# A change to a kernel

A Trainium2 kernel in raw Bass. Each change is traced through the code before it is run; then its result is given, and at the end why.

## The inputs

From the reference program:

~~~python
D_MODEL = 1024
BATCH = 1
SEQ = 256
DEPTH = 2
DEC_BATCH = 8
DEC_SEQ = 4
PAST_LEN = 2048
PAGE_SIZE = 128
N_MIXERS = 2
N_CONV_LAYERS = (DEPTH + N_MIXERS - 1) // N_MIXERS
N_RET_LAYERS = DEPTH // N_MIXERS
CONV_DIM = D_MODEL
CONV_WIDTH = 3
RET_HEADS = 4
RET_DK = D_MODEL // RET_HEADS
RET_DV = 2 * RET_DK
RET_CHUNK = 128
ROPE_BASE = 10000.0
N_MEM = 256
XA_HEADS = 4
XA_DIM = D_MODEL // XA_HEADS
XA_WIDTH = XA_HEADS * XA_DIM
N_GROUPS = 4
EXPERTS_PER_GROUP = 8
N_EXPERTS = N_GROUPS * EXPERTS_PER_GROUP
TOP_K_IN_GROUP = 2
EXPERT_FF = 256
EPS = 1e-6
CONV_MIX_W = 3 * CONV_DIM
CONV_IN = CONV_MIX_W + XA_WIDTH
CONV_OUT_IN = CONV_DIM + XA_WIDTH
RET_MIX_W = 2 * RET_HEADS * RET_DK + 2 * RET_HEADS * RET_DV
RET_IN = RET_MIX_W + XA_WIDTH
RET_OUT_IN = RET_HEADS * RET_DV + XA_WIDTH
kernel_name = 'hybrid_conv_retention_hmoe_step'
_drawn_inputs = setup_inputs
def setup_inputs(seed: int = 0) -> dict:
    key = jax.random.key(seed)
    ks = jax.random.split(key, 24)
    f32 = jnp.float32
    def nrm(k, shape, scale):
        return jax.random.normal(k, shape, f32) * scale
    return {
        'x_prompt': nrm(ks[0], (BATCH, SEQ, D_MODEL), 1.0),
        'x_sample': nrm(ks[1], (DEC_BATCH, DEC_SEQ, D_MODEL), 1.0),
        'state_conv': nrm(ks[2], (N_CONV_LAYERS, DEC_BATCH, CONV_WIDTH - 1, CONV_DIM), 1.0),
        'state_ret': nrm(ks[3], (N_RET_LAYERS, DEC_BATCH, RET_HEADS, RET_DK, RET_DV), 0.25),
        'cache_mem_k': nrm(ks[4], (DEPTH, DEC_BATCH, N_MEM, XA_HEADS, XA_DIM), 1.0),
        'cache_mem_v': nrm(ks[5], (DEPTH, DEC_BATCH, N_MEM, XA_HEADS, XA_DIM), 1.0),
        'mem_prompt': nrm(ks[6], (BATCH, N_MEM, D_MODEL), 1.0),
        'norm_mix': 1.0 + nrm(ks[7], (DEPTH, D_MODEL), 0.02),
        'norm_ffn': 1.0 + nrm(ks[8], (DEPTH, D_MODEL), 0.02),
        'mem_norm': 1.0 + nrm(ks[9], (DEPTH, D_MODEL), 0.02),
        'w_mem_kv': nrm(ks[10], (DEPTH, D_MODEL, 2 * XA_WIDTH), D_MODEL ** -0.5),
        'conv_w_in': nrm(ks[11], (N_CONV_LAYERS, D_MODEL, CONV_IN), D_MODEL ** -0.5),
        'conv_w': nrm(ks[12], (N_CONV_LAYERS, CONV_WIDTH, CONV_DIM), CONV_WIDTH ** -0.5),
        'conv_w_out': nrm(ks[13], (N_CONV_LAYERS, CONV_OUT_IN, D_MODEL), CONV_OUT_IN ** -0.5),
        'ret_w_in': nrm(ks[14], (N_RET_LAYERS, D_MODEL, RET_IN), D_MODEL ** -0.5),
        'ret_gn': 1.0 + nrm(ks[15], (N_RET_LAYERS, RET_HEADS * RET_DV), 0.02),
        'ret_w_out': nrm(ks[16], (N_RET_LAYERS, RET_OUT_IN, D_MODEL), RET_OUT_IN ** -0.5),
        'moe_w_group': nrm(ks[17], (DEPTH, D_MODEL, N_GROUPS), D_MODEL ** -0.5),
        'moe_w_router': nrm(ks[18], (DEPTH, D_MODEL, N_EXPERTS), D_MODEL ** -0.5),
        'moe_w_gate_up': nrm(ks[19], (DEPTH, N_EXPERTS, D_MODEL, 2 * EXPERT_FF), D_MODEL ** -0.5),
        'moe_w_down': nrm(ks[20], (DEPTH, N_EXPERTS, EXPERT_FF, D_MODEL), EXPERT_FF ** -0.5),
        'final_norm': 1.0 + nrm(ks[21], (D_MODEL,), 0.02),
    }
def setup_inputs(seed=0):
    import zlib
    import numpy as np
    out = dict(_drawn_inputs(seed))
    spreads = {}
    factors = {'mem_norm': 2.768, 'ret_gn': 3.099, 'final_norm': 2.752}
    for name, (base, spread) in spreads.items():
        noise = np.random.default_rng([zlib.crc32(name.encode()), seed]).standard_normal(out[name].shape)
        drawn = base * np.exp(spread * noise) if base else spread * noise
        out[name] = __import__('jax').numpy.asarray(drawn.astype(out[name].dtype))
    for name, factor in factors.items():
        out[name] = (out[name] * factor).astype(out[name].dtype)
    return out
~~~

## The kernel

This version passes the check below. Parts that the changes do not touch are left out, as marked.

~~~python
from contextlib import ExitStack
import numpy as np
import concourse.bass as bass
from concourse import mybir
F32 = mybir.dt.float32
I32 = mybir.dt.int32
U32 = mybir.dt.uint32
ALU = mybir.AluOpType
ACT = mybir.ActivationFunctionType
AX = mybir.AxisListType
P = 128
D = 1024
KD = D // P
TP, NB, NS = 256, 8, 4
TD = NB * NS
T = TP + TD
PAST = 2048
NM = 256
# ... lines 19 to 23 left out
EPS = 1e-6
SLOT = 4096
R = 7
SPILL = 6
CAP = 32
PASSES = -(-T // CAP)
PK = 4
PACKS = NE // PK
# ... lines 32 to 55 left out
AT = {name: n for n, name in enumerate(RING)}
SPILL_AT = {("dn", (l, PACKS - 1, 1)): l for l in range(2)}
# ... lines 58 to 64 stand in the diff
        at += w
# ... lines 66 to 72 stand in the diff
        at += w
    return out, at
CC, NCC = constant_columns()
PC, NPC = parameter_columns()
def build(nc, a):
    with ExitStack() as ctx:
# ... lines 79 to 81 left out
        def S(name):
            if name not in sems:
                sems[name] = ctx.enter_context(nc.semaphore(name))
            return sems[name]
        ring = sb("ring", R * SLOT)
        cst = sb("cst", NCC)
        par = sb("par", NPC)
        xT_ = sb("xT", KD * T)
        hT_ = sb("hT", KD * T)
        small = sb("small", 96)
        arena = sb("arena", 20992)
        bank = [ctx.enter_context(nc.psum_tensor(f"bank{i}", [P, 512], F32)) for i in range(8)]
        def C(name, rows=P):
            o, w = CC[name]
            return cst[0:rows, o:o + w]
        def G(name):
            o, w = PC[name]
            return par[:, o:o + w]
        def ar(off, n):
            return arena[:, off:off + n]
        def v3(ap, k):
            return ap.rearrange("p (k t) -> p k t", k=k)
        HM1, KTO, VO, SQO, CATO, PHO, QMO = 0, 2048, 4096, 6144, 8448, 15360, 18688
        xT, hT = v3(xT_[:, :], KD), v3(hT_[:, :], KD)
        hm1 = v3(ar(HM1, KD * NM), KD)
        KT = v3(ar(KTO, 2048), 8)
        V = v3(ar(VO, 2048), 2)
        sq = v3(ar(SQO, KD * T), KD)
# ... lines 110 to 115 stand in the diff
        qm_diag = qm.rearrange("p h (b x) -> p h b x", x=TD + NS)[:, :, :, 0:NS]
        c_sb = [ar(SQO + 288 * i, T) for i in range(2)]
        full = [ar(SQO + 576 + 306 * i, 306) for i in range(2)]
        yc = [ar(SQO + 1188 + 288 * i, T) for i in range(2)]
        stc = v3(ar(PHO + 2304, 128), 8)
        cvp = v3(ar(PHO + 2432, 16), 8)
        cvs = v3(ar(PHO + 2448, 128), 8)
# ... lines 123 to 126 left out
        qTh, kTh = v3(ar(PHO, 576), 2), v3(ar(PHO + 576, 576), 2)
        vtok = v3(ar(PHO + 2304, 1024), 2)
        s1, on = v3(ar(HM1, 1024), 2), v3(ar(HM1 + 1024, 1024), 2)
        ktail, ST = v3(ar(SQO, 512), 2), ar(SQO + 512, 384)
        rot = ar(SQO + 896, 288)
# ... lines 132 to 137 left out
        idle = small[0:1, 62:63]
        nrm = ar(PHO + 2752, 576)
        ms, rstd = nrm[:, 0:288], nrm[:, 288:576]
# ... lines 141 to 176 left out
        def slot(s):
            return ring[:, s * SLOT:(s + 1) * SLOT]
        def landed(eng, name):
            n = AT[name]
            eng.wait_ge(S(f"landed{n % R}"), 16 * (n // R + 1))
            return slot(n % R)
        def beside(name):
            half = SLOT // 2
            o = (CATO + 2048, KTO, CATO + 2048)
            kind = EXTRA[name]
            if kind == 3:
                return hT_[:, 0:half], ar(HM1, half)
            return ar(o[kind], half), ar(o[kind] + half, half)
# ... lines 190 to 195 left out
                [bank[b][:, 0:T] for b in (4, 5, 4, 5)]
# ... lines 197 to 203 stand in the diff
            k, c = name
            if k in ("gu", "dn"):
                l, i, part = c
                eng.wait_ge(S("gu_sum" if k == "gu" else "y_sum"), (4 if k == "gu" else 2) * (PACKS * l + i) + part + 1)
                return
            sem, v = {"kv0": ("kv_sum", 2 * (c + 1)), "kv1": ("kv_sum", 8 + 2 * (c + 1)),
# ... lines 210 to 213 left out
                      "st": (f"state_stored{c % 2}", 16 * (c // 2 + 1))}[k]
# ... lines 215 to 223 stand in the diff
                    return a["wkv"][4 * int(k[2]) + c]
                if k in ("kc0", "kc1", "vc0", "vc1"):
                    return a[k[0] + "c"][4 * int(k[2]) + c]
                if k in ("gu", "dn"):
                    l, i, part = c
                    return a[k][((4 if k == "gu" else 2) * (PACKS * l + i)) + part]
                return a[k][c]
            def spill(L):
                sp.wait_ge(S(f"npass{L}"), 1)
                more = sp.value_load(npass[0:1, L:L + 1], min_val=0, max_val=PASSES - 1)
                with sp.If(more > 0):
                    sp.wait_ge(S("y_added"), KD * PACKS * (L + 1))
                    with sp.Fori(0, more) as p:
                        with sp.Fori(0, PACKS) as i:
                            sp.wait_ge(S(f"spill_dve{L}"), p * (STEP_DVE * PACKS) + i * STEP_DVE + SPILL_DVE["began"])
                            for j in range(SPILL):
                                src = a["gu"][bass.ds(i * 4 + (L * 4 * PACKS + j), 1)] if j < 4 else \
# ... lines 241 to 243 left out
                    sp.wait_ge(S(f"spilled{L}"), 1)
            def load_beside(name):
                l = name[1][0]
                kind = EXTRA[name]
                if kind == 1:
                    sp.wait_ge(S("dec_pv"), 4 * l + 4)
                if kind == 1:
                    sp.wait_ge(S("keys_stored1"), 16)
                    sp.wait_ge(S("values_stored1"), 16)
                if kind in (0, 2):
                    sp.wait_ge(S("proj"), KD * (l + 1))
                if kind == 3:
                    sp.wait_ge(S("ret_stored"), 16 * H)
                    sp.wait_ge(S("h_turned"), 2 * KD)
                src, dst = source(name), beside(name)
                for q in range(2):
                    sp.dma_start(dst[q], src[:, q * (SLOT // 2):(q + 1) * (SLOT // 2)]).then_inc(S(f"beside{kind}"), 16)
            for name in SEQ:
# ... lines 262 to 264 left out
                n = AT[name]
# ... lines 266 to 276 stand in the diff
                if name in COLLECTED:
                    pe.wait_ge(S("squares_added"), COLLECTED[name] + 1)
                for k in (0, KD - 1) if name in COLLECTED else range(KD):
                    pe.wait_ge(S("squared"), KD * NORM[name] + k + 1)
                    mm = pe.matmul(bank[7][:, 0:n], C("ones"), sq[:, k, 0:n], start=(k == 0), stop=(k == KD - 1))
                mm.then_inc(S("sumsq"), 1)
            KV_BANKS = ((0, 1, 2, 3, 4, 5, 6, 7), (3, 4, 4, 7, 4, 7, 4, 7))
# ... lines 284 to 295 stand in the diff
                    mm.then_inc(S("kv_sum"), 1)
                    return
                for k in range(KD):
                    mm = pe.matmul(bank[KV_BANKS[i][j]][:, :], src[:, k, mb * P:(mb + 1) * P], w[:, k, :],
                                   start=(k == 0), stop=(k == KD - 1))
                mm.then_inc(S("kv_sum"), 1)
            def attention(i):
                pe.wait_ge(S("qmask_x"), i + 1)
                for c in range(4):
                    k2 = landed(pe, (f"kc{i}", c)).rearrange("p (b h m) -> p b h m", b=2, h=8)
                    for bi in range(2):
                        for dt in range(2):
                            for h in range(H):
                                b = 2 * c + bi
                                mm = pe.matmul(bank[0][32 * h:32 * h + 32, 0:NM],
# ... lines 311 to 389 left out
            def partial_logits(i, k):
# ... lines 391 to 394 left out
                pe.matmul(bank[6][0:NG + NE, 0:T], wr[:, k, :], hT[:, k, :], start=(k == 0), stop=(k == KD - 2),
                          skip_group_check=True).then_inc(S("partial"), 1)
            def turn_scaled(i, k):
                if k >= 2:
                    pe.wait_ge(S("htok_out"), KD * i + k - 1)
                for b, (t0, n) in enumerate(BLK):
                    mm = pe.transpose(bank[5 + 2 * (k % 2)][0:n, b * P:(b + 1) * P], hT[:, k, t0:t0 + n], C("ident"))
# ... lines 402 to 408 stand in the diff
                              start=(b == 0), stop=False, skip_group_check=True)
                pe.wait_ge(S("partial_out"), i + 1)
                for b, (t0, n) in enumerate(BLK):
                    pe.matmul(bank[0][0:n, 40 * b:40 * b + E], lpart[0:E, t0:t0 + n], C("ident", E)[:, 0:E],
                              start=(b == 0), stop=False, skip_group_check=True)
            def last_sums(i):
# ... lines 415 to 417 left out
                for b, (t0, n) in enumerate(BLK):
                    mm = pe.matmul(bank[0][0:n, 40 * b:40 * b + E], hT[:, k, t0:t0 + n], wr[:, k, :],
                                   start=False, stop=True, skip_group_check=True)
                mm.then_inc(S("logits"), 1)
                pe.wait_ge(S("squared"), KD * NORM[f"ffn{i}"] + KD)
                for b, (t0, n) in enumerate(BLK):
                    mm = pe.matmul(bank[1][0:n, b:b + 1], sq[:, k, t0:t0 + n], C("ones")[:, 0:1],
# ... lines 425 to 479 left out
            def turn_act():
                for f in range(2):
                    mm = pe.transpose(bank[3][:, f * P:(f + 1) * P], act_[:, f * P:(f + 1) * P], C("ident"))
                return mm
            def turn_picked(n, src):
                for k in range(4):
                    mm = pe.transpose(bank[n][:, k * P:(k + 1) * P], src[:, (4 * n + k) * P:(4 * n + k + 1) * P],
                                      C("ident"))
# ... lines 488 to 490 left out
            def experts(L):
# ... lines 492 to 494 left out
                def turn_x(i):
                    pe.wait_ge(S("xg_out_a"), PACKS * L + i + 1)
# ... lines 497 to 507 stand in the diff
                            pe.wait_ge(S("y_added"), KD * PACKS * L + KD * i + o - 2)
                        spread(o).then_inc(S("spread"), 1)
# ... lines 510 to 513 left out
                for i in range(PACKS):
                    if i == PACKS - 1:
                        pe.wait_ge(S(f"npass{L}"), 1)
                        more = pe.value_load(npass[0:1, L:L + 1], min_val=0, max_val=PASSES - 1)
                    pe.wait_ge(S("xt_out_a"), PACKS * L + i + 1)
                    pe.wait_ge(S("xt_out_d"), PACKS * L + i + 1)
                    if i >= 2:
                        pe.wait_ge(S("y_added"), KD * PACKS * L + KD * (i - 1))
# ... lines 522 to 527 left out
                    if L == 0 and i in MEMORY_IN:
                        j = 2 * MEMORY_IN[i]
                        memory_kv(1, j)
                        pe.wait_ge(S("gt_out"), i)
                        memory_kv(1, j + 1)
# ... lines 533 to 539 left out
                    if i:
                        combine(i - 1)
                    if i + 1 < PACKS:
                        turn_x(i + 1)
# ... lines 544 to 550 stand in the diff
                        with pe.Fori(0, PACKS) as i:
                            it = p * PACKS + i
# ... lines 553 to 558 left out
                            for c in range(4):
                                pe.wait_ge(S(f"spill_landed{L}"), it * (16 * SPILL) + 16 * SPILL)
                                mm = gate_up_chunk(c, halves(slot(c)), xgT_x)
# ... lines 562 to 567 left out
                            for n in range(2):
                                mm = down_half(n, slot(4 + n))
# ... lines 570 to 572 left out
                            for o in range(KD):
                                if o >= 3:
# ... lines 575 to 580 stand in the diff
                for o in range(4):
                    drained(c, o)
                    for k in range(KD):
                        if normed and o == 0:
                            pe.wait_ge(S("normed"), normed - KD + k + 1)
# ... lines 586 to 602 stand in the diff
                if c >= 2 and o == 0:
                    pe.wait_ge(S("conv_out"), c - 1)
                    pe.wait_ge(S("qx_out0"), c - 1)
            for c in range(8):
                project_in("cin", c, hT, conv_drained)
# ... lines 608 to 614 left out
            norm_sum("mix1", T)
            pe.wait_ge(S("ms_out"), 3)
            dec_t = slice(TP, T)
# ... lines 618 to 663 left out
            def keys_and_scores(h):
# ... lines 665 to 693 left out
                pe.matmul(bank[6][:, :], C("fold"), ocr, start=True, stop=True).then_inc(S("r_vfold"), 1)
# ... lines 695 to 739 left out
            project_in("rin", 0, hT, query_drained, normed=NORM_DONE["mix1"])
            for h in range(H):
                values(h)
                keys_and_scores(h)
                project_in("rin", 3 * h + 2, hT, gate_drained)
                cross_states(h)
                turn_outputs(h)
                project_in("rin", 3 * h + 3, hT, query_drained)
            def last_drained(c, o):
# ... lines 749 to 754 left out
                else:
                    if o == 2:
                        pe.wait_ge(S("r_normed"), 9)
                        for e in range(4):
                            mm = pe.transpose(bank[7][:, e * P:(e + 1) * P], on[:, 0, e * P:(e + 1) * P], C("ident"))
# ... lines 760 to 762 left out
            project_in("rin", 13, hT, last_drained)
# ... lines 764 to 766 left out
            attention(1)
# ... lines 768 to 787 stand in the diff
                    act.wait_ge(S("conv_stored"), 32)
# ... lines 789 to 792 left out
            def residual_squares(i):
                for k in range(KD):
# ... lines 795 to 799 left out
                           .then_inc(S("partial_out"), 1)
# ... lines 801 to 807 stand in the diff
                if c == 0:
# ... lines 809 to 811 left out
                for j in (2 * c, 2 * c + 1):
                    act.wait_ge(S("kv_sum"), 8 + j + 1)
                    dst = KT[:, 2 * j:2 * j + 2, :] if c < 2 else v3(V[:, j % 2, (c - 2) * 512:(c - 1) * 512], 2)
                    act.activation(dst, v3(bank[(3, 4, 4, 7, 4, 7, 4, 7)[j]][:, :], 2), ACT.Copy) \
                       .then_inc(S("kv1_out"), 1)
                if c == 1:
                    act.wait_ge(S("kv1_out"), 4)
                    act.dma_start(a["out_mk"][1], KT).then_inc(S("keys_stored1"), 16)
# ... lines 820 to 823 left out
            def store_state(h, f):
# ... lines 825 to 827 left out
                act.dma_start(a["out_rs"][2 * h + f], slot(AT[("st", 2 * h + f)] % R)) \
# ... lines 829 to 835 stand in the diff
                        act.wait_ge(S("p_turned"), 9 * i + j - 1)
                    src = bank[0] if j == 0 else bank[1 + (j - 1) % 2]
                    act.activation(Pm[j % 2], src[:, 0:NM], ACT.Exp, bias=nb_[:, j:j + 1], scale=1.0 / 16,
# ... lines 839 to 843 left out
                act.activation(od, bank[7][:, 0:NM], ACT.Copy).then_inc(S("od_out"), 1)
# ... lines 845 to 851 left out
            def route(i):
# ... lines 853 to 859 left out
                for b in range(3):
                    act.activation(g4[:, b, :], rl[:, b, 0:NG], ACT.Exp, bias=ng[:, b:b + 1],
                                   scale=rstd3[:, b:b + 1], accum_out=gs[:, b:b + 1]).then_inc(S("g_exp"), 1)
                act.wait_ge(S("e_max"), i + 1)
                for b in range(3):
                    act.activation(e8[:, b, :], em8[:, b, :], ACT.Exp, bias=ne[:, b:b + 1],
                                   scale=rstd3[:, b:b + 1], accum_out=es[:, b:b + 1]).then_inc(S("e_exp"), 1)
            def experts(L):
# ... lines 868 to 875 left out
                for i in range(PACKS):
                    if i == PACKS - 1:
                        act.wait_ge(S(f"npass{L}"), 1)
                        more = act.value_load(npass[0:1, L:L + 1], min_val=0, max_val=PASSES - 1)
                    act.wait_ge(S("gu_sum"), 4 * PACKS * L + 4 * i + 4)
                    act.activation(tg, bank[2][:, 0:FF], ACT.Tanh, scale=0.5).then_inc(S("tanh"), 1)
# ... lines 882 to 889 left out
                    if i + 1 < PACKS:
# ... lines 891 to 896 stand in the diff
                            it = p * PACKS + i
# ... lines 898 to 906 stand in the diff
            for c in range(8):
# ... lines 908 to 918 left out
            squares("mix1", xT, T, lambda k: act.wait_ge(S("y_added"), KD * (PACKS - 1) + k + 1))
            for h in range(H):
# ... lines 921 to 930 left out
                for o in range(4):
# ... lines 932 to 935 left out
                    act.activation(th[o % 2], bk, ACT.Tanh, scale=0.5).then_inc(S("r_tanh"), 1)
# ... lines 937 to 953 left out
                g = slice(32 * h, 32 * h + 32)
# ... lines 955 to 965 left out
            attention(1)
# ... lines 967 to 973 stand in the diff
                chain(dve, "vector_chain", ins)
            def add_square(name, n, k):
                if k < 1 or k == KD - 1:
                    return
                dve.wait_ge(S("squared"), KD * NORM[name] + k + 1)
                ins = dve.tensor_tensor(sq[:, 0, 0:n], sq[:, 0, 0:n], sq[:, k, 0:n], ALU.add)
                if k < KD - 2:
                    V_(ins)
                else:
                    ins.then_inc(S("squares_added"), 1)
            def norm(name, src, dests, n):
                dve.wait_ge(S("ms_out"), SUMS[name] + 1)
                V_(dve.reciprocal(rstd[:, 0:n], ms[:, 0:n]))
                for dst, gname in dests:
                    for k in range(KD):
                        dve.scalar_tensor_tensor(out=dst[:, k, :], in0=src[:, k, :], scalar=G(gname)[:, k:k + 1],
                                                 in1=rstd[:, 0:n], op0=ALU.mult, op1=ALU.mult) \
                           .then_inc(S("normed"), 1)
            def memory_kv():
                for j in range(4, 8):
                    dve.wait_ge(S("kv_sum"), j + 1)
                    dve.tensor_copy(V[:, j % 2, (j // 2 - 2) * 512:(j // 2 - 1) * 512], bank[j][:, :]) \
                       .then_inc(S("v_out"), 1)
            def attention(i, xo):
                qd = qx[:, :, TP:T].rearrange("p h (b s) -> p h b s", s=NS)
                dve.tensor_copy(qm_diag, qd).then_inc(S("qmask_x"), 1)
                def maximum(j):
# ... lines 1001 to 1004 left out
                    src = bank[0] if j == 0 else bank[1 + (j - 1) % 2]
# ... lines 1006 to 1084 left out
                dve.tensor_tensor(M, M, C("valid").unsqueeze(2).to_broadcast([P, 3, NE]), ALU.mult) \
# ... lines 1086 to 1111 left out
                V_(dve.tensor_scalar(cgt[0:1, :], C("thr")[0:1, :], cmx[0:1, 0:1], None, ALU.is_lt))
# ... lines 1113 to 1115 left out
                return dve.tensor_tensor(onehot, C("slots").unsqueeze(1).unsqueeze(1).to_broadcast([P, 3, PK, CAP]),
                                         rk[:, :, bass.ds(e, PK)].unsqueeze(3).to_broadcast([P, 3, PK, CAP]),
                                         ALU.is_equal)
            def slot_gates(e):
                return dve.tensor_tensor(gated, onehot,
                                         Gm[:, :, bass.ds(e, PK)].unsqueeze(3).to_broadcast([P, 3, PK, CAP]), ALU.mult)
# ... lines 1122 to 1125 left out
            def add_rows(o):
                return dve.tensor_tensor(xT[:, o, :], xT[:, o, :], bank[2 + o % 3][:, 0:T], ALU.add)
            def experts(L):
# ... lines 1129 to 1134 left out
                    dve.wait_ge(S("x_picked"), PACKS * L + i + 1)
                    dve.tensor_copy(xg[:, 512:1024], bank[1][:, :]).then_inc(S("xg_out_d"), 1)
# ... lines 1137 to 1144 stand in the diff
                gates_known(L)
                gates(0)
# ... lines 1147 to 1151 left out
                for i in range(PACKS):
                    if i == PACKS - 1:
                        dve.wait_ge(S(f"npass{L}"), 1)
                        more = dve.value_load(npass[0:1, L:L + 1], min_val=0, max_val=PASSES - 1)
# ... lines 1156 to 1161 left out
                    if i:
                        add_pack(i - 1)
                    if i + 1 < PACKS:
                        turned_out(i + 1)
                        dve.wait_ge(S("gt_turned"), PACKS * L + i + 1)
                        gates(i + 1)
# ... lines 1168 to 1176 stand in the diff
                    with dve.Fori(0, more) as p:
                        dve.tensor_scalar(rk, rk, -float(CAP), None, ALU.add).then_inc(S(f"spill_shift{L}"), 1)
# ... lines 1179 to 1209 left out
                    dve.memset(cmx[0:1, :], 0.0).then_inc(S(f"spilled{L}"), 1)
            def group_norm(srcs, dests, ready, h):
# ... lines 1212 to 1216 left out
                dve.tensor_scalar(mv[:, 1:2 * n:2], mv[:, 1:2 * n:2], EPS, None, ALU.add).then_inc(S("r_var"), 1)
# ... lines 1218 to 1222 left out
            def states_out(h, n):
                f, dt = divmod(n, 2)
                st = slot(AT[("st", 2 * h + f)] % R).rearrange("p (j d n) -> p j d n", j=4, d=2)
                if dt == 0:
                    landed(dve, ("st", 2 * h + f))
                for j in range(4):
                    dve.wait_ge(S("d_add"), 16 * h + 4 * n + j + 1)
# ... lines 1230 to 1238 stand in the diff
            norm("mix0", xT, ((hT, "mix0"),), T)
            memory_kv()
            V_(dve.memset(qm_, 0.0))
            for c in range(8):
                bk = [bank[4 * (c % 2) + o][:, 0:T] for o in range(4)]
                f, y = full[c % 2], yc[c % 2]
# ... lines 1245 to 1299 left out
            for h in range(H):
# ... lines 1301 to 1305 left out
                for c in range(2):
                    dve.tensor_scalar(ktail[:, c, :], bank[7][:, c * 256:(c + 1) * 256],
                                      C("tail")[:, 2 * h + c:2 * h + c + 1], None, ALU.mult).then_inc(S("r_ktail"), 1)
# ... lines 1309 to 1314 left out
                dve.tensor_tensor(STd[g, :], bank[4][g, 3 * P:3 * P + TD], C("dmask")[g, :], ALU.mult).then_inc(S("r_std"), 1)
# ... lines 1316 to 1351 left out
            norm("final", xT, ((hT, "final"),), T)
# ... lines 1353 to 1359 stand in the diff
            def route(i):
# ... lines 1361 to 1363 left out
                pool.tensor_tensor(rstd3, ms3, C("neghalf"), ALU.pow).then_inc(S("rstd_tok"), 1)
            def experts(L):
                pool.wait_ge(S(f"npass{L}"), 1)
                more = pool.value_load(npass[0:1, L:L + 1], min_val=0, max_val=PASSES - 1)
# ... lines 1368 to 1374 stand in the diff
            pool.dma_start(a["out_cvp"], cvp).then_inc(S("conv_stored"), 16)
# ... lines 1376 to 1379 left out
            for h in range(H):
                pool.wait_ge(S("r_var"), h + 1)
                pool.tensor_tensor(gv[:, 0:2], mv[:, 1:4:2], C("neghalf")[:, 0:2], ALU.pow).then_inc(S("r_pow"), 1)
                pool.wait_ge(S("r_s1out"), 2 * h + 2)
                pool.dma_start(a["out_rp"][h], s1).then_inc(S("ret_stored"), 16)
            pool.wait_ge(S("r_var"), H + 1)
# ... lines 1386 to 1396 stand in the diff
                pool.wait_ge(S(f"keys_stored{i}"), 16)
# ... lines 1398 to 1400 left out
OUTS = {"out_y": (P, KD, T), "out_cvp": (P, 8, 2), "out_cvs": (P, 8, 16), "out_rp": (H, P, 2, DV),
        "out_rs": (2 * H, P, SLOT), "out_mk": (2, P, KD, NM), "out_mv": (2, NM, D)}
def feature_major(v, k):
    return np.ascontiguousarray(v.reshape(-1, k, P).transpose(2, 1, 0))
def tiles(w, kt, per):
    n = w.shape[1] // P
    w = w.reshape(kt, P, n // per, per, P)
    return np.ascontiguousarray(w.transpose(2, 1, 3, 0, 4).reshape(n // per, P, per * kt * P))
def constants():
    f = np.float32
    c = np.zeros((P, NCC), f)
    def put(name, v):
        o, w = CC[name]
        c[:, o:o + w] = v
# ... lines 1415 to 1429 left out
    put("decay", decay.transpose(1, 0, 2, 3).reshape(P, -1))
# ... lines 1431 to 1433 left out
    put("dmask", dm.reshape(P, TD))
    put("inner", np.exp((np.arange(NS) + 1)[None, :] * lg[:, None]).reshape(1, -1))
    last = (2 * P - 1) - (P * np.arange(2)[None, :] + i[:, None])
    put("tail", (np.exp(last[:, None, :] * lg[None, :, None]) / 16.0).reshape(P, -1))
    row, tok = i // TD, i % TD
    mine = tok[:, None] // NS == 4 * np.arange(2)[None, :] + row[:, None]
    put("kvm", (mine[:, None, :] * np.exp((NS - 1 - tok % NS)[:, None] * lg[None, :])[:, :, None] / 16.0)
# ... lines 1441 to 1447 stand in the diff
    put("thr", CAP * np.arange(1, PASSES))
    return c
def lay_out(x):
    o = {"cst": constants()}
    o["xT"] = feature_major(np.concatenate([x["x_prompt"][0], x["x_sample"].reshape(TD, D)]), KD)
# ... lines 1453 to 1459 stand in the diff
    w = x["conv_w_in"][0].reshape(D, 4, 8, P)
    o["cin"] = tiles(w.transpose(0, 2, 1, 3)[:, :, [1, 2, 0, 3]].reshape(D, -1), KD, 4)
# ... lines 1462 to 1468 left out
    for h in range(H):
        o["rin"][3 * h + 1] = heads[4 * h + 2].reshape(KD, P, DV).transpose(1, 0, 2).reshape(P, SLOT)
    o["rout"] = tiles(x["ret_w_out"][0], 24, 1)
    o["kc"] = np.ascontiguousarray(x["cache_mem_k"].reshape(2, 4, 2, NM, 8, P).transpose(0, 1, 5, 2, 4, 3)
                                   .reshape(8, P, SLOT))
    o["vc"] = np.ascontiguousarray(x["cache_mem_v"].reshape(2, 4, 2, 2, P, D).transpose(0, 1, 4, 2, 3, 5)
# ... lines 1475 to 1503 left out
    for n, shape in OUTS.items():
# ... lines 1505 to 1508 left out
~~~

## The check

Each version is built for the chip and then run in the instruction-level simulator with its race detector on. The run must end, and the outputs must be finite and agree with the reference within bounds. A version can fail by a data race, a semaphore race, a deadlock, NaN or inf, wrong values, a read of memory that it has not written, or a refusal by the build. The simulator fills memory that was never written with NaN and refuses most reads of bytes that still belong to an earlier tile.

## Change 1, to the kernel above

~~~diff
--- before.py
+++ after.py
@@ -58,7 +58,7 @@
 def constant_columns():
     cols = [("ident", P), ("ones", P), ("tri", P), ("iota", NE), ("cos", T), ("sin", T),
             ("decay", H * 2 * P), ("dmask", TD), ("inner", H * NS), ("tail", 2 * H), ("kvm", 2 * H), ("fold", P),
-            ("neghalf", 3), ("eps", 1), ("valid", 3), ("thr", PASSES - 1), ("slots", CAP)]
+            ("neghalf", 3), ("valid", 3), ("thr", PASSES - 1), ("slots", CAP)]
     at, out = 0, {}
     for n, w in cols:
         out[n] = (at, w)
@@ -66,7 +66,7 @@
     return out, at
 def parameter_columns():
     cols = [("mix0", 8), ("mix1", 8), ("ffn0", 8), ("ffn1", 8), ("mem0", 8), ("mem1", 8), ("final", 8),
-            ("gn", 16), ("cw", 24)]
+            ("gn", 16), ("cw", 24), ("eps", 1)]
     at, out = 0, {}
     for n, w in cols:
         out[n] = (at, w)
@@ -110,6 +110,7 @@
         cat = v3(ar(CATO, 24 * T), 24)
         memT = v3(ar(CATO, KD * NM), KD)
         hm0 = v3(ar(CATO + 2048, KD * NM), KD)
+        hmu = v3(ar(CATO + 4096, KD * NM), KD)
         qx = v3(ar(PHO, 8 * T), 8)
         qm_ = ar(QMO, 8 * T)
         qm = v3(qm_, 8)
@@ -197,7 +198,7 @@
         counts = {}
         block = ctx.enter_context(nc.Block())
         NORM = {"mem": 0, "mix0": 1, "ffn0": 2, "mix1": 3, "ffn1": 4, "final": 5}
-        COLLECTED = {"mix0": 0}
+        COLLECTED = {"mem": 0, "mix0": 1}
         SUMS = {"mem": 0, "mix0": 1, "mix1": 2, "final": 3}
         NORM_DONE = {"mem": 16, "mix0": 24, "mix1": 32, "final": 40}
         def wait_used(eng, name):
@@ -215,9 +216,13 @@
             eng.wait_ge(S(sem), v)
         @block.sync
         def _(sp):
-            sp.dma_start(memT, a["memT"]).then_inc(S("mem_in"), 16)
+            sp.dma_start(par[:, :], a["par"]).then_inc(S("par_in"), 16)
+            for q in range(2):
+                sp.dma_start(memT[:, 4 * q:4 * q + 4, :], a["memT"][:, 4 * q:4 * q + 4, :]).then_inc(S(f"mem_in{q}"), 16)
+            first = v3(slot(0), KD)
+            sp.dma_start(first[:, :, 0:256], a["wkv"][0].rearrange("p (k n) -> p k n", k=KD)[:, :, 0:256]) \
+              .then_inc(S("first_keys"), 16)
             sp.dma_start(cst[:, :], a["cst"]).then_inc(S("const_in"), 16)
-            sp.dma_start(par[:, :], a["par"]).then_inc(S("const_in"), 16)
             def source(name):
                 k, c = name
                 if k in ("kv0", "kv1"):
@@ -266,11 +271,18 @@
                 if n >= R:
                     wait_used(sp, RING[n - R])
                 src = source(name)
-                sp.dma_start(slot(n % R)[:, 0:src.shape[1]], src).then_inc(S(f"landed{n % R}"), 16)
+                if n == 0:
+                    sp.dma_start(first[:, :, 256:512], src.rearrange("p (k n) -> p k n", k=KD)[:, :, 256:512]) \
+                      .then_inc(S("landed0"), 16)
+                else:
+                    sp.dma_start(slot(n % R)[:, 0:src.shape[1]], src).then_inc(S(f"landed{n % R}"), 16)
                 if n == 0:
                     sp.dma_start(xT, a["xT"]).then_inc(S("x_in"), 16)
                 if name in SPILL_AT:
                     spill(SPILL_AT[name])
+            for k0, k1 in ((0, 4), (6, 8)):
+                sp.wait_ge(S("normed"), NORM_DONE["final"] - KD + k1)
+                sp.dma_start(a["out_y"][:, k0:k1], hT[:, k0:k1]).then_inc(S("y_stored"), 16)
         @block.tensor
         def _(pe):
             def norm_sum(name, n):
@@ -284,12 +296,20 @@
             def memory_kv(i, j):
                 c, mb = divmod(j, 2)
                 src = (hm0, hm1)[i]
-                w = v3(landed(pe, (f"kv{i}", c)), KD)
+                if i == 0 and c == 0:
+                    src = hmu
+                if i == 0 and j == 0:
+                    pe.wait_ge(S("first_keys"), 16)
+                    w = v3(slot(0), KD)
+                else:
+                    w = v3(landed(pe, (f"kv{i}", c)), KD)
                 if c < 2:
                     for o in range(2):
                         f = (2 * mb + o) * P
                         for k in range(KD):
                             if i == 0 and j == 0 and o == 0:
+                                pe.wait_ge(S("gained"), k + 1)
+                            if i == 0 and j == 2 and o == 0:
                                 pe.wait_ge(S("normed"), k + 1)
                             mm = pe.matmul(bank[KV_BANKS[i][j]][:, o * NM:(o + 1) * NM], w[:, k, f:f + P],
                                            src[:, k, :], start=(k == 0), stop=(k == KD - 1), skip_group_check=True)
@@ -402,7 +422,7 @@
                 mm.then_inc(S("h_turned"), 1)
             def partial_sums(i):
                 E = NG + NE
-                pe.wait_ge(S("squares_added"), i + 2)
+                pe.wait_ge(S("squares_added"), i + 3)
                 pe.wait_ge(S("res_add"), KD * i + 5)
                 for b, (t0, n) in enumerate(BLK):
                     pe.matmul(bank[1][0:n, b:b + 1], sq[:, 0, t0:t0 + n], C("ones")[:, 0:1],
@@ -497,11 +517,13 @@
                     turn_picked(0, xg).then_inc(S("xg_turned"), 1)
                     pe.wait_ge(S("xg_out_d"), PACKS * L + i + 1)
                     turn_picked(1, xg).then_inc(S("xg_turned"), 1)
-                def combine(i):
-                    pe.wait_ge(S("y_out_a"), PACKS * L + i + 1)
-                    pe.wait_ge(S("y_out_d"), PACKS * L + i + 1)
+                def combine(i, part=range(KD)):
                     pe.wait_ge(S("gt_out"), PACKS * L + i + 1)
-                    for o in range(KD):
+                    for o in part:
+                        if o == 0:
+                            pe.wait_ge(S("y_out_a"), PACKS * L + i + 1)
+                        if o == 4:
+                            pe.wait_ge(S("y_out_d"), PACKS * L + i + 1)
                         if o == 1:
                             pe.wait_ge(S("actT_out"), PACKS * L + min(i + 2, PACKS))
                         if o >= 3:
@@ -544,7 +566,11 @@
                     pe.wait_ge(S("actT_out"), PACKS * L + i + 1)
                     for n in range(2):
                         down_half(n, landed(pe, ("dn", (L, i, n)))).then_inc(S("y_sum"), 1)
-                combine(PACKS - 1)
+                        if L == 1 and i == PACKS - 1:
+                            combine(i, range(4 * n, 4 * n + 4))
+                            final_sums(range(4 * n, 4 * n + 4), "squared", KD * NORM["final"]).then_inc(S("final_sum"), 1)
+                if L == 0:
+                    combine(PACKS - 1)
                 with pe.If(more > 0):
                     pe.wait_ge(S("y_added"), KD * PACKS * L + KD * PACKS)
                     with pe.Fori(0, more) as p:
@@ -575,6 +601,13 @@
                                     pe.wait_ge(S(f"spill_dve{L}"), it * STEP_DVE + (SPILL_DVE["rows_out"] + o - 2))
                                 spread(o).then_inc(S(f"spill_pe{L}"), 1)
                             pe.wait_ge(S(f"spill_dve{L}"), it * STEP_DVE + SPILL_DVE["added"])
+                    if L == 1:
+                        final_sums(range(KD), "spill_squared", 0).then_inc(S("spill_sum"), 1)
+            def final_sums(ks, ready, first):
+                for k in ks:
+                    pe.wait_ge(S(ready), first + k + 1)
+                    mm = pe.matmul(bank[7][:, 0:T], C("ones"), hT[:, k, :], start=(k == 0), stop=(k == KD - 1))
+                return mm
             def project_in(name, c, src, drained, normed=None):
                 outs = rin_banks(c) if name == "rin" else [bank[4 * (c % 2) + o][:, 0:T] for o in range(4)]
                 w = landed(pe, (name, c)).rearrange("p (o k n) -> p o k n", o=4, k=KD)
@@ -586,17 +619,20 @@
                         mm = pe.matmul(outs[o], w[:, o, k, :], src[:, k, :],
                                        start=(k == 0), stop=(k == KD - 1))
                     mm.then_inc(S(name + "_sum"), 1)
-            pe.wait_ge(S("const_in"), 32)
+            memory_kv(0, 0)
+            pe.wait_ge(S("const_in"), 16)
             norm_sum("mem", NM)
+            memory_kv(0, 1)
             pe.wait_ge(S("ms_out"), 1)
-            for j in range(4):
+            for j in (2, 3):
                 memory_kv(0, j)
             norm_sum("mix0", T)
             for j in range(4, 8):
                 if j == 7:
                     pe.wait_ge(S("ms_out"), 2)
                 memory_kv(0, j)
-            pe.wait_ge(S("kt_out"), 4)
+            pe.wait_ge(S("keys_scaled"), 2)
+            pe.wait_ge(S("kt_out"), 2)
             pe.wait_ge(S("v_out"), 4)
             pe.wait_ge(S("normed"), NORM_DONE["mix0"])
             def conv_drained(c, o):
@@ -768,20 +804,19 @@
             project_out(1, 24)
             route(1)
             experts(1)
-            norm_sum("final", T)
         @block.scalar
         def _(act):
             def squares(name, src, n, ready):
                 if SUMS[name]:
                     act.wait_ge(S("sumsq"), SUMS[name])
-                act.activation(idle, C("eps")[0:1, :], ACT.Sqrt)
+                act.activation(idle, G("eps")[0:1, :], ACT.Sqrt)
                 for k in range(KD):
                     ready(k)
                     act.activation(sq[:, k, 0:n], src[:, k, :], ACT.Square).then_inc(S("squared"), 1)
                 act.wait_ge(S("sumsq"), SUMS[name] + 1)
                 if SUMS[name]:
                     act.wait_ge(S("normed"), NORM_DONE[name] - 8)
-                act.activation(ms[:, 0:n], bank[7][:, 0:n], ACT.Sqrt, scale=1.0 / D, bias=C("eps")) \
+                act.activation(ms[:, 0:n], bank[7][:, 0:n], ACT.Sqrt, scale=1.0 / D, bias=G("eps")) \
                    .then_inc(S("ms_out"), 1)
             def rows_out(i, k):
                 if k == 0 and i == 0:
@@ -801,7 +836,7 @@
                     act.wait_ge(S("res_add"), KD * i + k + 1)
                     act.activation(sq[:, k, :], xT[:, k, :], ACT.Square).then_inc(S("squared"), 1)
             def memory_kv():
-                for j in range(4):
+                for j in (2, 3):
                     act.wait_ge(S("kv_sum"), j + 1)
                     act.activation(KT[:, 2 * j:2 * j + 2, :], v3(bank[j][:, :], 2), ACT.Copy).then_inc(S("kt_out"), 1)
             def memory_ahead(c):
@@ -829,7 +864,7 @@
                     .then_inc(S(f"state_stored{f}"), 16)
             def attention(i):
                 act.wait_ge(S("normed"), NORM_DONE[f"mix{i}"])
-                act.activation(idle, C("eps")[0:1, :], ACT.Exp)
+                act.activation(idle, G("eps")[0:1, :], ACT.Exp)
                 for j in range(9):
                     act.wait_ge(S("neg_max"), 9 * i + j + 1)
                     if j >= 2:
@@ -891,6 +926,11 @@
                         turned_out(i + 1)
                     act.wait_ge(S("y_sum"), 2 * PACKS * L + 2 * i + 1)
                     act.activation(yo[:, 0:512], bank[5][:, :], ACT.Copy).then_inc(S("y_out_a"), 1)
+                if L == 1:
+                    act.activation(idle, G("eps")[0:1, :], ACT.Sqrt)
+                    for k in range(KD):
+                        act.wait_ge(S("y_added"), KD * PACKS + KD * (PACKS - 1) + k + 1)
+                        act.activation(hT[:, k, :], xT[:, k, :], ACT.Square).then_inc(S("squared"), 1)
                 with act.If(more > 0):
                     with act.Fori(0, more) as p:
                         with act.Fori(0, PACKS) as i:
@@ -898,9 +938,15 @@
                             act.wait_ge(S(f"spill_pe{L}"), it * STEP_PE + SPILL_PE["gate_up"])
                             act.activation(tg, bank[2][:, 0:FF], ACT.Tanh, scale=0.5).then_inc(S(f"spill_tanh{L}"), 1)
                             act.wait_ge(S(f"spill_dve{L}"), it * STEP_DVE + SPILL_DVE["added"])
-            act.wait_ge(S("const_in"), 32)
-            act.wait_ge(S("mem_in"), 16)
-            squares("mem", memT, NM, lambda k: None)
+                    if L == 1:
+                        act.wait_ge(S("final_sum"), 2)
+                        act.wait_ge(S(f"spilled{L}"), 1)
+                        act.activation(idle, G("eps")[0:1, :], ACT.Sqrt)
+                        for k in range(KD):
+                            act.activation(hT[:, k, :], xT[:, k, :], ACT.Square).then_inc(S("spill_squared"), 1)
+                        act.wait_ge(S("spill_sum"), 1)
+            act.wait_ge(S("par_in"), 16)
+            squares("mem", memT, NM, lambda k: act.wait_ge(S(f"mem_in{k // 4}"), 16))
             act.wait_ge(S("x_in"), 16)
             squares("mix0", xT, T, lambda k: None)
             memory_kv()
@@ -967,7 +1013,10 @@
             residual_squares(1)
             route(1)
             experts(1)
-            squares("final", xT, T, lambda k: act.wait_ge(S("y_added"), KD * PACKS + KD * (PACKS - 1) + k + 1))
+            act.wait_ge(S("final_sum"), 2)
+            act.activation(ms, bank[7][:, 0:T], ACT.Sqrt, scale=1.0 / D, bias=G("eps")).then_inc(S("ms_out"), 1)
+            act.wait_ge(S("normed"), NORM_DONE["final"] - 2)
+            act.dma_start(a["out_y"][:, 4:6], hT[:, 4:6]).then_inc(S("y_stored"), 16)
         @block.vector
         def _(dve):
             def V_(ins):
@@ -1137,8 +1186,8 @@
                 def turned_out(i):
                     dve.wait_ge(S("xg_turned"), 2 * PACKS * L + 2 * i + 2)
                     dve.tensor_copy(xgT[:, 4:8, :], v3(bank[1][:, :], 4)).then_inc(S("xt_out_d"), 1)
-                def add_pack(i):
-                    for o in range(KD):
+                def add_pack(i, part=range(KD)):
+                    for o in part:
                         dve.wait_ge(S("spread"), KD * PACKS * L + KD * i + o + 1)
                         add_rows(o).then_inc(S("y_added"), 1)
                 select(0)
@@ -1168,9 +1217,11 @@
                     if i + 2 < PACKS:
                         dve.wait_ge(S("gated"), PACKS * L + i + 2)
                         select(i + 2)
+                    if L == 1 and i == PACKS - 1:
+                        add_pack(i, range(4))
                     dve.wait_ge(S("y_sum"), 2 * PACKS * L + 2 * i + 2)
                     dve.tensor_copy(yo[:, 512:1024], bank[6][:, :]).then_inc(S("y_out_d"), 1)
-                add_pack(PACKS - 1)
+                add_pack(PACKS - 1, range(4 * L, KD))
                 with dve.If(more > 0):
                     dve.wait_ge(S("y_added"), KD * PACKS * L + KD * PACKS)
                     dve.memset(cmx[0:1, :], 0.0).then_inc(S(f"spill_dve{L}"), 1)
@@ -1230,9 +1281,21 @@
                     dve.scalar_tensor_tensor(out=st[:, j, dt, :], in0=st[:, j, dt, :],
                                              scalar=float(np.exp(NS * LOGG[h])), in1=bank[j][:, :],
                                              op0=ALU.mult, op1=ALU.add).then_inc(S("d_state"), 1)
-            dve.wait_ge(S("const_in"), 32)
-            dve.wait_ge(S("mem_in"), 16)
+            dve.wait_ge(S("par_in"), 16)
+            for k in range(KD):
+                dve.wait_ge(S(f"mem_in{k // 4}"), 16)
+                dve.tensor_scalar(hmu[:, k, :], memT[:, k, :], G("mem0")[:, k:k + 1], None, ALU.mult) \
+                   .then_inc(S("gained"), 1)
+            for k in range(KD):
+                add_square("mem", NM, k)
             norm("mem", memT, ((hm0, "mem0"), (hm1, "mem1")), NM)
+            for j in range(2):
+                dve.wait_ge(S("kv_sum"), j + 1)
+                dve.tensor_tensor(KT[:, 2 * j:2 * j + 2, :], v3(bank[j][:, :], 2),
+                                  rstd[:, 0:NM].unsqueeze(1).to_broadcast([P, 2, NM]), ALU.mult) \
+                   .then_inc(S("keys_scaled"), 1)
+            dve.wait_ge(S("const_in"), 16)
+            dve.wait_ge(S("keys_scaled"), 2)
             dve.wait_ge(S("x_in"), 16)
             for k in range(KD):
                 add_square("mix0", T, k)
@@ -1353,7 +1416,8 @@
         @block.gpsimd
         def _(pool):
             def store_memory():
-                pool.wait_ge(S("kt_out"), 4)
+                pool.wait_ge(S("kt_out"), 2)
+                pool.wait_ge(S("keys_scaled"), 2)
                 pool.dma_start(a["out_mk"][0], KT).then_inc(S("keys_stored0"), 16)
                 pool.wait_ge(S("v_out"), 4)
                 pool.dma_start(a["out_mv"][0].rearrange("(m p) n -> p m n", p=P), V).then_inc(S("values_stored0"), 16)
@@ -1368,7 +1432,7 @@
                 pool.wait_ge(S("y_added"), KD * PACKS * L + KD * PACKS)
                 with pool.If(more > 0):
                     pool.wait_ge(S(f"spilled{L}"), 1)
-            pool.wait_ge(S("const_in"), 32)
+            pool.wait_ge(S("const_in"), 16)
             pool.dma_start(stc, a["stc"]).then_inc(S("states_in"), 16)
             store_memory()
             pool.wait_ge(S("conv_out"), 8)
@@ -1386,11 +1450,7 @@
             pool.tensor_tensor(gv[:, 0:1], mv[:, 1:2], C("neghalf")[:, 0:1], ALU.pow).then_inc(S("r_pow"), 1)
             route(1)
             experts(1)
-            for q in range(2):
-                ks = slice(4 * q, 4 * q + 4)
-                pool.wait_ge(S("normed"), NORM_DONE["final"] - 4 + 4 * q)
-                pool.dma_start(a["out_y"][:, ks], hT[:, ks]).then_inc(S("y_stored"), 16)
-            pool.wait_ge(S("y_stored"), 32)
+            pool.wait_ge(S("y_stored"), 48)
             pool.wait_ge(S("conv_stored"), 32)
             pool.wait_ge(S("ret_stored"), 16 * H)
             for i in range(2):
@@ -1441,7 +1501,6 @@
         .reshape(P, -1))
     put("fold", tok[:, None] == tok[None, :])
     put("neghalf", -0.5)
-    put("eps", EPS)
     tok = np.arange(3)[None, :] * P + i[:, None]
     put("slots", 1 + np.arange(CAP))
     put("valid", tok < T)
@@ -1453,7 +1512,8 @@
     o["memT"] = feature_major(x["mem_prompt"][0], KD)
     cols = [x["norm_mix"][0], x["norm_mix"][1], x["norm_ffn"][0], x["norm_ffn"][1], x["mem_norm"][0],
             x["mem_norm"][1], x["final_norm"], x["ret_gn"][0]]
-    par = [c.reshape(-1, P).T for c in cols] + [x["conv_w"][0].reshape(3, 8, P).transpose(2, 1, 0).reshape(P, 24)]
+    par = [c.reshape(-1, P).T for c in cols] + [x["conv_w"][0].reshape(3, 8, P).transpose(2, 1, 0).reshape(P, 24),
+                                                             np.full((P, 1), EPS, np.float32)]
     o["par"] = np.ascontiguousarray(np.concatenate(par, 1))
     o["wkv"] = np.ascontiguousarray(x["w_mem_kv"].reshape(2, KD, P, 4, 512).transpose(0, 3, 2, 1, 4)
                                     .reshape(8, P, SLOT))
~~~

### Trace

1. Hunks in order.
   - `eps` moves from `cst` to `par`. `hmu` is added at CATO+4096. `COLLECTED` gains `mem`.
   - SP: `par_in`, `mem_in0/1`, `first_keys`, and a split first slot load. Two `out_y` stores move to SP.
   - PE `memory_kv`: j=0,1 read `hmu` (`gained`). `partial_sums` waits i+3.
   - PE `combine` takes a part and waits `y_out_d` only at o=4. The last pack of L=1 interleaves with `final_sums` (bank 7, `hT`).
   - PE start order changes, as do the `kt_out`/`keys_scaled` counts.
   - ACT: `G("eps")`, keys j=2,3 only, final squares into `hT`, a spill repeat, `ms`, one `out_y` store.
   - DVE: `add_pack` parts, `gained`, squares of mem, scaled keys.
   - Pool: new counts. Host: `eps` in `par`.

2. Space of `hmu`. CATO+4096 = 12544, plus 2048 = 14592. `memT` is 8448..10496, `hm0` is 10496..12544, and PHO is 15360. It overlaps only `cat`, which is filled later.

3. First load. Does j=0 read only what `first_keys` covers? f is 0 and 128, so columns 0..255 of each 512. j=1 reads 256..511 after `landed0` reaches 16, and PE has already waited `first_keys`. Slot 0 is reused after `kv_sum` 2, which follows both loads. The two DMAs have separate semaphores, so no partial counts mix.

4. `mem_in0` and `mem_in1` each carry one DMA of 16. ACT and DVE wait `mem_in{k // 4}` per k. `gained` reaches 8, and PE waits k+1 inside o=0 of j=0, so j=1 is covered by the same queue.

5. Collected squares. `add_square("mem")` runs for k=1..6, and the last raises `squares_added` to 1. PE then sums `sq[:, 0]` and `sq[:, 7]`. ACT overwrites `sq` for mix0 only after `sumsq` 1. mix0 gives 2, so ffn i gives i+3, matching `partial_sums`.

6. Scaled keys. (W·gain·x)·rstd per token equals the former product. DVE reads banks 0 and 1 after `kv_sum` 1 and 2, with one PSUM input and one SBUF input, which is legal. `rstd` is rewritten after `keys_scaled` 2. PE reuses banks 0..3 after `keys_scaled` 2 and `kt_out` 2. j=2 needs `normed`, which DVE raises before it waits for `kv_sum`, so no cycle forms.

7. Constants. ACT drops `const_in` but waits `sumsq` 1, which PE raises after waiting for `cst`. DVE waits `const_in` before mix0. `C("eps")` in hidden lines cannot be seen.

8. `combine`, ordinary packs. The old code waited `y_out_d` ≥ 8L+i+1 before o=0. DVE raises that after `add_pack(i - 1)`, so it also proved that banks 2, 3, 4 of the previous pack had been read. Now o=0..3 lack it. Is there a substitute? `spread(o)` goes to the bank read by `bank[2 + o % 3]`. For combine(i) inside iteration i+1, PE has already waited `y_added` ≥ 64L + 8i, since `if i >= 2` tests iteration i+1. For i=1..6 that covers all adds through pack i-1. At i=0 the earlier adds of that layer do not exist. These trips close.

9. `combine(7)` for L=1 runs in iteration 7, not iteration 8.
   - The iteration's wait is `y_added` ≥ 64+48 = 112, so packs 0..5 are added.
   - combine(6) then runs. Its o=7 waited 64+48+7-2 = 117, so adds 0..4 of pack 6 are done.
   - Adds 5, 6, 7 (values 118, 119, 120) may be pending. They read banks 4, 2 and 3.
   - PE then waits `actT_out` 16, runs `down_half(0)`, and enters `combine(i, range(0, 4))`. It waits `gt_out` 16 and `y_out_a` 16 before `spread(0)` writes bank 2.

10. Does any of these waits imply `y_added` ≥ 119?
    - `y_out_a` is ACT's copy of bank 5, after `y_sum` 31. `y_sum` comes from PE, and no DVE add is in that chain.
    - `actT_out` 16 is awaited by combine(6) at o=1, before spread 6 exists. It therefore cannot follow DVE's add 6, or the kernel would have deadlocked.
    - `gt_out` 16: its producer is left out. On DVE the printed tail after `if i: add_pack(i - 1)` is `turned_out`, `gates`, `select`, layer 1's `add_pack(i, range(4))` at the last pack, and the `yo` copy, with no `gt_out`. If DVE makes it, it comes in the lines before `add_pack`. If ACT makes it, no printed line ties it to the adds.
    - `down_half`'s body is left out. The spill path calls it with only n and a slot, so it has no pack index for such a wait.

11. So `spread(0)` of pack 7 writes bank 2 with nothing printed ordering it after `add_rows(6)` of pack 6. `spread(1)` on bank 3 against add 7 and `spread(2)` on bank 4 against add 5 are equally open. Only o=3 waits 121. The down projection and ACT copy make real overlap unlikely, but elapsed time is no ordering. The Trainium skill's PSUM page asks for semaphore guards per bank and quadrant.

12. L=0 has the same gap. `combine(PACKS - 1)` after the loop also starts at o=0 with only `gt_out` and `y_out_a`. The known `y_added` is 53 from combine(6)'s o=7, while bank 2 needs 55. Before the change `y_out_d` 8 implied 56. This pair comes earlier in the run.

13. DVE side of the split. `add_pack(7, range(4))` stands before the `y_sum` 32 wait, and PE's o=3 needs 121, which DVE supplies. PE then issues `down_half(1)`, and DVE copies bank 6. Adds 4..7 follow via `range(4 * L, KD)`, while L=0 does all eight. No deadlock.

14. `final_sums`. ACT squares into `hT` after `y_added` 121..128. The kind-3 weights in `hT_` could be readers, but the printed down path uses only `landed`, so they belong to gate/up, which PE finished before these spreads. Bank 7 accumulates over two calls, with start at k=0 and stop at k=7.

15. Spill branch. PE has waited `squared` 48 before any spill step, so ACT's reads of `xT` precede DVE's spill adds. ACT rewrites `hT` after `final_sum` 2 and `spilled1`. PE repeats the sum, and ACT waits `spill_sum` 1. The counts agree.

16. Stores. SP waits `normed` 36 and 40, and ACT waits 38 for 4:6. Three stores give 48, which Pool awaits.

17. Weighing. Arithmetic, counts and the startup path hold. The moved `y_out_d` wait carried the only printed proof that the previous pack's adds had left banks 2..4 before the last `combine` of each layer. A detector that follows semaphore ordering should report a PE write to bank 2 against a DVE read, first in layer 0. A hidden wait behind `gt_out` is the remaining way to a pass. The forecast is a data race.

Verdict before the run: it fails with a data race (chance of passing: 17 in 100).

### Result

The version failed with a data race.

~~~text
PsumBankConflict: PSUM bank conflict (core 0): PE WRITE(bank2) and the earlier DVE READ(bank2) both use PSUM bank 2, partitions 0-31, and nothing orders them: the earlier instruction is DVE instruction #387 and engine PE is only synchronized with DVE instructions through #385.
Prior Instruction I-6417 : DVE TensorTensor wait:S[spread]>=55 out=[dt.float32@xT_set+1728:[[2304, 128], [1, 288]]] in=[dt.float32@xT_set+1728:[[2304, 128], [1, 288]], dt.float32@bank2_set:[[512, 128], [1, 288]]] op=AluOpType.add  update:S[y_added]++1
Current Instruction I-2304 :  PE Matmult wait:S[y_out_a]>=8 out=[dt.float32@bank2_set:[[512, 128], [1, 288]]] in=[dt.float32@arena_set+8160:[[20992, 128], [1, 288]], dt.float32@arena_set+8448:[[20992, 128], [1, 128]]] start_tensor_calc=True stop_tensor_calc=True tile_size=(128, 128) tile_position=(0, 0)  update:S[spread]++1
~~~

## Trying a fix

Step 12 found it. PE's I-2304, waiting `y_out_a` 8, is `spread(0)` of layer 0's `combine(7)`; DVE #387, waiting `spread` 55, is add 6 of pack 6. `combine` must first wait for 56; the same line supplies 120 for step 9's layer 1.

~~~diff
--- before.py
+++ after.py
@@ -522,4 +522,5 @@
                     for o in part:
                         if o == 0:
+                            pe.wait_ge(S("y_added"), KD * PACKS * L + KD * i)
                             pe.wait_ge(S("y_out_a"), PACKS * L + i + 1)
                         if o == 4:
~~~

At `o == 0` the wait covers every add of the previous pack, so banks 2, 3 and 4 are free of those adds. For packs 1 to 6 the iteration's own wait already asks for that count. For pack 7 the counts 56 and 120 need only spreads already issued, and DVE adds them before the last `yo` copy, so no deadlock forms. The remaining risk is a second fault in layer 1's new final sums, bank 7 or `hT`. Chance of passing: 84 in 100.

The patched version passed the check.

The run confirms that `combine(7)` is ordered after pack 6's adds in both layers, and that the final sums in bank 7 and `hT` hold; the patched version was not run on a chip. The patch cures the fault and leaves the `y_out_d` wait at o=4. The wait asks for one add more than `spread(0)` needs: 55 or 119 would do at o=0, with 56 or 120 at o=1.

## Why change 1 failed

Two engines may use one PSUM bank and quadrant only with a semaphore between them: the message applies this rule, and the Trainium skill's PSUM page states it. Before the change, the `y_out_d` wait at o=0 supplied that order, because DVE raises it after `add_pack(i - 1)`. On a chip an overlap raises `PSUM_COLLISION` and spoils data, and an early write replaces rows not yet added. How often this would occur was not run.

The trace in hindsight. Step 12 decided it, and the run bears out its count of the adds that PE knew to be done.

One remark is false, without bearing on the failure: step 2 says that `hmu` overlaps only `cat`, but `beside` for kinds 0 and 2 puts its second half at CATO+4096, the same columns. Those loads wait for `proj` ≥ `KD * (l + 1)`, which comes after the reads of `hmu`.

Steps 10 and 17 left `gt_out` open because its producer is not printed; the result settles that it does not order the pair in layer 0. Step 10's remark on `down_half` and step 14's on the kind-3 weights also rest on left-out lines.

The layer 1 form in steps 9 to 11 was not reached by the failing run. The patched version closes it with the same line, which waits for 64+56 = 120.

To carry over. When a wait is moved later in a loop over rotating buffers, such as PSUM banks, list what else its count implied through the producer's program order, and recheck the last trip, where no next iteration's wait stands in.
